# Semaphore recycling point, last low-part split in project_out_and_norm, and placement of the ahead low splits in the last routing head

A Trainium2 kernel in raw Bass, reviewed for correctness before it was run.

## The reference

~~~python
import jax, jax.numpy as jnp
from jax import lax
import numpy as np
D_MODEL = 1024
BATCH = 1
SEQ = 1024
DEPTH = 1
CHUNK = 64
HEAD_DIM = 64
NORM_EPS = 1e-6
SB_HEADS = 4
SB_BLOCK = 128
SWA_HEADS = 4
SWA_KV_HEADS = 2
SWA_GROUP = SWA_HEADS // SWA_KV_HEADS
SWA_WINDOW = 128
SWA_WINDOW_CHUNKS = SWA_WINDOW // CHUNK
GLA_HEADS = 4
GLA_DK = 64
GLA_DV = 128
GLA_GATE_RANK = 16
GLA_GATE_TAU = 16.0
SB_W = SB_HEADS * HEAD_DIM
SWA_QW = SWA_HEADS * HEAD_DIM
SWA_KVW = SWA_KV_HEADS * HEAD_DIM
GLA_KW = GLA_HEADS * GLA_DK
GLA_VW = GLA_HEADS * GLA_DV
MIX_W = SB_W + SWA_QW + GLA_VW
IN_SPLITS = (SB_W, SB_W, SB_W, SWA_QW, SWA_KVW, SWA_KVW, GLA_KW, GLA_KW, GLA_VW, GLA_VW, GLA_GATE_RANK)
IN_W = sum(IN_SPLITS)
PEER_HEADS = 8
PEER_KEYS = 128
PEER_EXPERTS = PEER_KEYS * PEER_KEYS
PEER_DQ = 256
PEER_TOPK = 16
PEER_TOKEN_BLOCK = 128
kernel_name = "hybrid_sb_swa_gla_peer_trunk"
F32 = jnp.float32
def rms_norm(x, gain):
    xf = x.astype(F32)
    y = xf * lax.rsqrt(jnp.mean(xf * xf, axis=-1, keepdims=True) + NORM_EPS)
    return (y * gain.astype(F32)).astype(x.dtype)
def alibi_slopes(n):
    return jnp.asarray(2.0 ** (-8.0 * np.arange(1, n + 1) / n), dtype=F32)
def stick_breaking_attention(q, k, v):
    B, S, H, d = q.shape
    scale = d ** -0.5
    outs = []
    for i in range(S // SB_BLOCK):
        q0, q1 = i * SB_BLOCK, (i + 1) * SB_BLOCK
        z = jnp.einsum('bthd,bshd->bhts', q[:, q0:q1], k[:, :q1], preferred_element_type=F32) * scale
        t_pos = q0 + jnp.arange(SB_BLOCK)[:, None]
        s_pos = jnp.arange(q1)[None, :]
        mask = s_pos < t_pos
        log_keep = jnp.where(mask, jax.nn.log_sigmoid(-z), 0.0)
        log_surv = lax.cumsum(log_keep, axis=3, reverse=True) - log_keep
        w = jnp.where(mask, jnp.exp(jax.nn.log_sigmoid(z) + log_surv), 0.0)
        outs.append(jnp.einsum('bhts,bshd->bthd', w.astype(v.dtype), v[:, :q1]))
    return jnp.concatenate(outs, axis=1)
def swa_sink_attention(q, k, v, g_q, g_k, sinks):
    B, S, _, d = q.shape
    nC = S // CHUNK
    L = SWA_WINDOW_CHUNKS * CHUNK
    q = rms_norm(q, g_q)
    k = rms_norm(k, g_k)
    qc = q.reshape(B, nC, CHUNK, SWA_KV_HEADS, SWA_GROUP, d)
    def band(x):
        xc = x.reshape(B, nC, CHUNK, SWA_KV_HEADS, d)
        parts = [jnp.pad(xc, ((0, 0), (o, 0), (0, 0), (0, 0), (0, 0)))[:, :nC]
                 for o in range(SWA_WINDOW_CHUNKS - 1, -1, -1)]
        return jnp.concatenate(parts, axis=2)
    kb, vb = band(k), band(v)
    logits = jnp.einsum('bnqhgd,bnkhd->bnhgqk', qc, kb, preferred_element_type=F32) * d ** -0.5
    qi = (SWA_WINDOW_CHUNKS - 1) * CHUNK + jnp.arange(CHUNK)
    kj = jnp.arange(L)
    dist = jnp.abs(qi[:, None] - kj[None, :]).astype(F32)
    slopes = alibi_slopes(SWA_HEADS).reshape(SWA_KV_HEADS, SWA_GROUP)
    bias = -slopes[:, :, None, None] * dist
    key_chunk = jnp.arange(nC)[:, None] - (SWA_WINDOW_CHUNKS - 1) + kj[None, :] // CHUNK
    valid = (key_chunk >= 0)[None, :, None, None, None, :]
    logits = jnp.where(valid, logits + bias, -jnp.inf)
    sink = jnp.broadcast_to(sinks.astype(F32).reshape(SWA_KV_HEADS, SWA_GROUP, 1, 1), logits.shape[:-1] + (1,))
    probs = jax.nn.softmax(jnp.concatenate([logits, sink], axis=-1), axis=-1)[..., :L]
    o = jnp.einsum('bnhgqk,bnkhd->bnqhgd', probs.astype(v.dtype), vb)
    return o.reshape(B, S, SWA_HEADS, d)
def gated_linear_attention(q, k, v, log_a):
    B, S, H, dk = q.shape
    dv = v.shape[-1]
    nC = S // CHUNK
    def chunks(x):
        return x.reshape(B, nC, CHUNK, H, x.shape[-1]).astype(F32)
    qc = chunks(q) * dk ** -0.5
    kc, vc = chunks(k), chunks(v)
    b = jnp.cumsum(chunks(log_a), axis=2)
    b_last = b[:, :, -1:]
    q_dec = qc * jnp.exp(b)
    k_inv = kc * jnp.exp(-b)
    k_end = kc * jnp.exp(b_last - b)
    causal = jnp.tril(jnp.ones((CHUNK, CHUNK), dtype=bool))
    a_intra = jnp.where(causal, jnp.einsum('bnthd,bnshd->bnhts', q_dec, k_inv), 0.0)
    o_intra = jnp.einsum('bnhts,bnshv->bnthv', a_intra, vc)
    chunk_decay = jnp.exp(b_last[:, :, 0])
    chunk_update = jnp.einsum('bnshd,bnshv->bnhdv', k_end, vc)
    def step(state, inp):
        decay, upd = inp
        return state * decay[..., None] + upd, state
    s0 = jnp.zeros((B, H, dk, dv), F32)
    _, s_prev = lax.scan(step, s0, (jnp.moveaxis(chunk_decay, 1, 0), jnp.moveaxis(chunk_update, 1, 0)))
    s_prev = jnp.moveaxis(s_prev, 0, 1)
    o_inter = jnp.einsum('bnthd,bnhdv->bnthv', q_dec, s_prev)
    return (o_intra + o_inter).reshape(B, S, H, dv).astype(v.dtype)
def hybrid_mixer(h, w_in, g_q, g_k, sinks, w_gla_a, b_gla_a, g_out, w_out):
    B, S, _ = h.shape
    proj = h @ w_in
    offsets = np.cumsum(IN_SPLITS)[:-1].tolist()
    (sb_q, sb_k, sb_v, swa_q, swa_k, swa_v,
     gla_q, gla_k, gla_v, gla_g, gla_lr) = jnp.split(proj, offsets, axis=-1)
    def heads(x, n):
        return x.reshape(B, S, n, -1)
    o_sb = stick_breaking_attention(heads(sb_q, SB_HEADS), heads(sb_k, SB_HEADS), heads(sb_v, SB_HEADS))
    o_swa = swa_sink_attention(heads(swa_q, SWA_HEADS), heads(swa_k, SWA_KV_HEADS),
                               heads(swa_v, SWA_KV_HEADS), g_q, g_k, sinks)
    log_a = jax.nn.log_sigmoid((gla_lr @ w_gla_a + b_gla_a).astype(F32)) / GLA_GATE_TAU
    o_gla = gated_linear_attention(heads(gla_q, GLA_HEADS), heads(gla_k, GLA_HEADS),
                                   heads(gla_v, GLA_HEADS), heads(log_a, GLA_HEADS))
    g_sb, g_swa, g_gla = jnp.split(g_out, [SB_W, SB_W + SWA_QW])
    o_sb = rms_norm(o_sb, g_sb.reshape(SB_HEADS, HEAD_DIM)).reshape(B, S, SB_W)
    o_swa = rms_norm(o_swa, g_swa.reshape(SWA_HEADS, HEAD_DIM)).reshape(B, S, SWA_QW)
    o_gla = rms_norm(o_gla, g_gla.reshape(GLA_HEADS, GLA_DV)).reshape(B, S, GLA_VW) * jax.nn.silu(gla_g)
    return jnp.concatenate([o_sb, o_swa, o_gla], axis=-1) @ w_out
def peer_block(hb, w_q, keys, u, v):
    T = hb.shape[0]
    K = PEER_TOPK
    q = (hb @ w_q).reshape(T, PEER_HEADS, 2, PEER_DQ // 2)
    s = jnp.einsum('thpd,pkd->thpk', q, keys, preferred_element_type=F32)
    top_s, top_i = lax.top_k(s, K)
    cand_s = (top_s[:, :, 0, :, None] + top_s[:, :, 1, None, :]).reshape(T, PEER_HEADS, K * K)
    cand_i = (top_i[:, :, 0, :, None] * PEER_KEYS + top_i[:, :, 1, None, :]).reshape(T, PEER_HEADS, K * K)
    best_s, pos = lax.top_k(cand_s, K)
    idx = jnp.take_along_axis(cand_i, pos, axis=-1)
    g = jax.nn.softmax(best_s, axis=-1)
    act = jax.nn.gelu(jnp.einsum('thkd,td->thk', u[idx], hb, preferred_element_type=F32), approximate=False)
    return jnp.einsum('thk,thkd->td', (g * act).astype(v.dtype), v[idx])
def peer_ffn(h, w_q, keys, u, v):
    B, S, D = h.shape
    hf = h.reshape(-1, PEER_TOKEN_BLOCK, D)
    y = lax.map(lambda hb: peer_block(hb, w_q, keys, u, v), hf)
    return y.reshape(B, S, D)
def setup_inputs(seed: int = 0) -> dict:
    key = jax.random.key(seed)
    ks = jax.random.split(key, 20)
    n = jax.random.normal
    L, D = DEPTH, D_MODEL
    return {
        "x": n(ks[0], (BATCH, SEQ, D), F32),
        "c": n(ks[1], (BATCH, D), F32),
        "w_ada": n(ks[2], (L, D, 6 * D), F32) * (0.3 * D ** -0.5),
        "b_ada": n(ks[3], (L, 6 * D), F32) * 0.01,
        "g_norm_mix": 1.0 + 0.02 * n(ks[4], (L, D), F32),
        "w_in": n(ks[5], (L, D, IN_W), F32) * D ** -0.5,
        "g_q": 1.0 + 0.02 * n(ks[6], (L, HEAD_DIM), F32),
        "g_k": 1.0 + 0.02 * n(ks[7], (L, HEAD_DIM), F32),
        "sinks": 0.5 * n(ks[8], (L, SWA_HEADS), F32),
        "w_gla_a": n(ks[9], (L, GLA_GATE_RANK, GLA_KW), F32) * GLA_GATE_RANK ** -0.5,
        "b_gla_a": 0.01 * n(ks[10], (L, GLA_KW), F32),
        "g_mix_out": 1.0 + 0.02 * n(ks[11], (L, MIX_W), F32),
        "w_out": n(ks[12], (L, MIX_W, D), F32) * MIX_W ** -0.5,
        "g_norm_ffn": 1.0 + 0.02 * n(ks[13], (L, D), F32),
        "w_peer_q": n(ks[14], (L, D, PEER_HEADS * PEER_DQ), F32) * D ** -0.5,
        "peer_keys": n(ks[15], (L, 2, PEER_KEYS, PEER_DQ // 2), F32) * (PEER_DQ // 2) ** -0.5,
        "peer_u": n(ks[16], (L, PEER_EXPERTS, D), F32) * D ** -0.5,
        "peer_v": n(ks[17], (L, PEER_EXPERTS, D), F32),
    }
def reference(x, c, w_ada, b_ada, g_norm_mix, w_in, g_q, g_k, sinks, w_gla_a, b_gla_a,
              g_mix_out, w_out, g_norm_ffn, w_peer_q, peer_keys, peer_u, peer_v):
    c_act = jax.nn.silu(c)
    for l in range(DEPTH):
        mod = (c_act @ w_ada[l] + b_ada[l])[:, None, :]
        shift1, scale1, gate1, shift2, scale2, gate2 = jnp.split(mod, 6, axis=-1)
        h = rms_norm(x, g_norm_mix[l]) * (1.0 + scale1) + shift1
        x = x + gate1 * hybrid_mixer(h, w_in[l], g_q[l], g_k[l], sinks[l], w_gla_a[l], b_gla_a[l],
                                     g_mix_out[l], w_out[l])
        h = rms_norm(x, g_norm_ffn[l]) * (1.0 + scale2) + shift2
        x = x + gate2 * peer_ffn(h, w_peer_q[l], peer_keys[l], peer_u[l], peer_v[l])
    return x
_drawn_inputs = setup_inputs
def setup_inputs(seed=0):
    import zlib
    import numpy as np
    out = dict(_drawn_inputs(seed))
    spreads = {}
    factors = {'b_ada': 3.414,
     'g_norm_mix': 6.988,
     'g_q': 8.0,
     'g_k': 8.0,
     'sinks': 8.0,
     'w_gla_a': 3.623,
     'b_gla_a': 64.0,
     'g_mix_out': 21.594,
     'g_norm_ffn': 26.198}
    for name, (base, spread) in spreads.items():
        noise = np.random.default_rng([zlib.crc32(name.encode()), seed]).standard_normal(out[name].shape)
        drawn = base * np.exp(spread * noise) if base else spread * noise
        out[name] = __import__('jax').numpy.asarray(drawn.astype(out[name].dtype))
    for name, factor in factors.items():
        out[name] = (out[name] * factor).astype(out[name].dtype)
    return out
~~~

## The kernel before

This version passed the check below.

Parts that the change does not touch are left out, as marked.

~~~python
from contextlib import ExitStack
import numpy as np
import concourse.bass as bass
from concourse import mybir
F32 = mybir.dt.float32
F32R = mybir.dt.float32r
BF16 = mybir.dt.bfloat16
U32 = mybir.dt.uint32
ALU = mybir.AluOpType
ACT = mybir.ActivationFunctionType
AX = mybir.AxisListType
LINE = 512
P = 128
T = 1024
NT = T // P
D = 1024
KD = D // P
HALF = 512
EPS = 1e-6
HD = 64
H = 4
DV = 128
CHUNK = 64
NC = T // CHUNK
RANK = 16
TAU = 16.0
PH = 8
KEYS = 128
TOPK = 16
NEG = -1.0e30
SOFT_LINEAR = 30.0
NFM = 8
TMW = 256
NTM = 7
TM_SBV, TM_SWQ, TM_SWK, TM_SWV, TM_GV, TM_GG = 0, 256, 512, 640, 768, 1280
QKG = 6
SWA_ORDER = (0, 2, 1, 3)
NA = 4
NB_TILES = NT - NA
TA = NA * P
TBD = NB_TILES * P
PICKS = P * NA
class Steps:
    def __init__(self, eng, sem):
        self.eng, self.sem, self.n = eng, sem, 0
    def link(self, ins):
        self.n += 1
        ins.then_inc(self.sem, 1)
        self.eng.wait_ge(self.sem, self.n)
TAKEN = []
def recycle(nc):
    nc.clear_and_free_semaphores(list(TAKEN))
    TAKEN.clear()
    nc.all_engine_barrier()
EXP_AND_LN = 6
def load_exp_and_ln(nc):
    nc.scalar.add_instruction(mybir.InstLoadActFuncSet(
        name=nc.get_next_instruction_name(), engine=mybir.EngineType.Activation, ins=[], outs=[],
        act_func_set_id=EXP_AND_LN))
def allocators(nc, ctx):
    def sb(name, shape, dt=F32):
        return ctx.enter_context(nc.sbuf_tensor(name, shape, dt, align_bytes=LINE if dt is F32R else 32))
    def ps(name, shape, dt=F32):
        return ctx.enter_context(nc.psum_tensor(name, shape, dt))
    def sem(name):
        TAKEN.append(nc.alloc_semaphore(name))
        return TAKEN[-1]
    return sb, ps, sem
class Norm:
    def __init__(self, nc, ctx, k, src, which, hi, lo, tag):
        sb, ps, sem = allocators(nc, ctx)
        self.nc, self.k, self.src, self.which, self.hi, self.lo = nc, k, src, which, hi, lo
        self.x = sb(tag + "x", [P, 4, D])
        self.square = sb(tag + "square", [P, D])
        self.ssq = sb(tag + "ssq", [P, NT])
# ... lines 76 to 82 left out
        (self.ssq_ready, self.std_ready, self.rstd_ready, self.normed, self.turned_ready, self.full_ready,
         self.hi_ready, self.lo_ready, self.eps_ready) = map(
            sem, [tag + n for n in ("ssq_ready", "std_ready", "rstd_ready", "normed", "turned_ready", "full_ready",
                                    "hi_ready", "lo_ready", "eps_ready")])
    def columns(self, parts, n):
        per = NT // len(parts)
        return parts[n // per][:, :, n % per * P:(n % per + 1) * P]
# ... lines 90 to 102 left out
    def split_high(self, act, n):
        act.wait_ge(self.full_ready, n + 1)
        self.nc.scalar.activation(self.columns(self.hi, n), self.full[:, n % 2], ACT.Copy).then_inc(self.hi_ready, 1)
    def prepare(self, dve):
        self.nc.vector.memset(self.eps[:], EPS).then_inc(self.eps_ready, 1)
# ... lines 108 to 116 left out
    def modulate(self, dve, n):
# ... lines 118 to 124 left out
        last.then_inc(self.full_ready, 1)
    def split_low(self, pool, n):
        pool.wait_ge(self.hi_ready, n + 1)
        self.nc.gpsimd.tensor_tensor(self.columns(self.lo, n), self.full[:, n % 2],
                                     self.columns(self.hi, n).bitcast(F32), ALU.subtract).then_inc(self.lo_ready, 1)
    def turn(self, pe, n):
        pe.wait_ge(self.normed, n + 1)
# ... lines 132 to 151 left out
    def on_gpsimd(self, pool):
        for n in range(NT):
            self.split_low(pool, n)
def adaln_and_norm(nc, k, d, constants, hi, lo):
    with ExitStack() as ctx:
        sb, ps, sem = allocators(nc, ctx)
        norm = Norm(nc, ctx, k, d["x"], 0, (hi,), (lo,), "n1_")
        HJ = KD // 2
        BUF = 4
# ... lines 161 to 253 left out
def project_in(nc, k, d, hi, lo, fm, tm, wide_row):
    with ExitStack() as ctx:
# ... lines 256 to 260 left out
        HJ = KD // 2
        BUFS = 4
        late = [(m, h) for m in (2, 5, 4, 3) for h in range(2)]
        LAST = len(late) * KD
# ... lines 265 to 272 left out
        ADD_AT, LOG_AT, SCAN_AT, EXP_AT, SCALE_AT = 3, 5, 9, 10, 11
# ... lines 274 to 287 left out
        PAIRS = NTM // 2
        jobs = [("lr", 0, RANK)] + [("fm", j, P) for j in range(NFM)] \
            + [("pair", j, TMW) for j in range(2 * PAIRS)] + [("tm", NTM - 1, TMW)]
        ACT_JOBS = NFM + 1
# ... lines 292 to 325 left out
        with nc.Block(no_gpsimd_drain=True) as block:
# ... lines 327 to 382 left out
            def _(dve):
# ... lines 384 to 398 left out
                def take(i):
# ... lines 400 to 403 left out
                    if m in (2, 5):
                        gate = (k.gate1, k.gate2)[which][:, at]
                        nc.vector.tensor_tensor(gate, gate, row, ALU.subtract).then_inc(row_taken, 1)
                    elif m == 3:
                        nc.vector.tensor_tensor(k.shift[:, which, js], k.b_col[:, m, js], row[:, 0:HJ],
                                                ALU.subtract).then_inc(row_taken, 1)
                    else:
                        s.link(nc.vector.tensor_tensor(column[:], k.b_col[:, m, js], row[:, 0:HJ], ALU.subtract))
                        nc.vector.scalar_tensor_tensor(k.scale[:, which, js], column[:], 1.0, k.g_col[:, which, js],
                                                       ALU.add, ALU.mult).then_inc(row_taken, 1)
# ... lines 414 to 435 left out
                for n, (kind, j, wide) in enumerate(jobs):
# ... lines 437 to 440 left out
                    nc.vector.tensor_tensor(wlo[:, 0:KD * wide], raw[:, n % 2, 0:KD * wide],
                                            whi[:, n % 2, 0:KD * wide].bitcast(F32), ALU.subtract).then_inc(lo_ready, 1)
                    if 2 <= n < len(late) + 2:
                        take(n - 2)
# ... lines 445 to 458 left out
            def _(pe):
# ... lines 460 to 481 left out
                for n, (kind, j, wide) in enumerate(jobs):
# ... lines 483 to 489 left out
                    if kind == "pair":
                        wh = whi[:, n % 2].rearrange("p (j k c) -> p k j c", j=2, c=TMW)
                        wl = wlo[:].rearrange("p (j k c) -> p k j c", j=2, c=TMW)
                        low_half, last_half = KD // 2 * (j % 2), j % 2 == 1
                        for i, t in enumerate(turns):
                            at = slice(t * P, (t + 1) * P)
# ... lines 496 to 502 left out
                            for kk in range(KD // 2):
                                for a in (hi, lo):
                                    nc.tensor.matmul(bank(t), a[:, low_half + kk, at], wh[:, kk],
                                                     start=not last_half and kk == 0 and a is hi, stop=False)
                        pe.wait_ge(lo_ready, n + 1)
                        for i, t in enumerate(turns):
                            at = slice(t * P, (t + 1) * P)
                            for kk in range(KD // 2):
                                mm = nc.tensor.matmul(bank(t), hi[:, low_half + kk, at], wl[:, kk], start=False,
                                                      stop=last_half and kk == KD // 2 - 1)
                            if i == NT - 1:
# ... lines 514 to 542 left out
def stick_breaking(nc, k, d, fm, tm, o, w_out, clear):
    units = [(h, j) for h in range(H) for j in range(NT - 1, -1, -1)]
    REST = slice(H * HD, D)
    SQRT_AT = NT + 1
    SCALE_AT = SQRT_AT + 3
    assert SCALE_AT + 2 * NT <= len(units)
    DEPTH = 3
# ... lines 550 to 762 left out
def sliding_window(nc, k, d, tm, o):
    W2 = 2 * P
    with ExitStack() as ctx:
# ... lines 766 to 769 left out
        logit = sb("sw_logit", [P, 2, H, W2])
        top = sb("sw_top", [P, 2, H])
        below = sb("sw_below", [P, 2, H])
        less_sinks = sb("sw_less_sinks", [P, H])
# ... lines 774 to 792 left out
        with nc.Block(no_gpsimd_drain=True) as block:
# ... lines 794 to 828 left out
            def _(dve):
# ... lines 830 to 842 left out
                for m in range(NT):
# ... lines 844 to 847 left out
                    s.link(nc.vector.scalar_tensor_tensor(logit[:, b, :, cols(m)], raw[:, :, cols(m)],
                                                          float(HD) ** -0.5, bias[:, :, cols(m)], ALU.mult, ALU.add))
                    nc.vector.tensor_reduce(top[:, b], logit[:, b, :, cols(m)], AX.X, ALU.max).then_inc(raw_taken, 1)
                    dve.wait_ge(raw_taken, m + 1)
                    if m >= 2:
                        dve.wait_ge(es_ready, m - 1)
                    s.link(nc.vector.scalar_tensor_tensor(below[:, b], top[:, b], -1.0, less_sinks[:], ALU.mult, ALU.min))
                    nc.vector.tensor_tensor(shifted[:, b], sinks[:], below[:, b], ALU.add).then_inc(logit_ready, 1)
                    if m >= 2:
# ... lines 857 to 1056 left out
def split_in_place(nc, ctx, name, shape, side="left"):
    start = -(-nc.sbuf_base // LINE) * LINE
    raw = ctx.enter_context(nc.sbuf_tensor(name, shape, F32, side=side, align_bytes=LINE))
    low = nc.alloc_sbuf_tensor_at(name + "_low", shape, F32R, offset=nc.sbuf_top if side == "right" else start)
    return raw, low
class Clear:
    PIECES = 8
# ... lines 1064 to 1084 left out
def project_out_and_norm(nc, k, d, o, w_out, x1, his, los, load_ahead):
    with ExitStack() as ctx:
        sb, ps, sem = allocators(nc, ctx)
        SLOTS = 3
        PIECES = 4
        KQ = KD // PIECES
# ... lines 1091 to 1102 left out
        turned_ready, hi_ready, lo_ready, whi_ready, wlo_ready, y_ready, gated_ready, x1_ready, stored, \
            ssq_ready, std_ready, rstd_ready, normed, turned2_ready, full_ready, hi2_ready, lo2_ready, eps_ready \
            = map(sem, ("po_turned_ready", "po_hi_ready", "po_lo_ready", "po_whi_ready", "po_wlo_ready", "po_y_ready",
                        "po_gated_ready", "po_x1_ready", "po_stored", "n2_ssq_ready", "n2_std_ready", "n2_rstd_ready",
# ... lines 1107 to 1109 left out
        def rows(a, t):
            return a[t * P:(t + 1) * P, :]
        def columns(parts, t):
            return parts[t // NA][:, :, t % NA * P:(t % NA + 1) * P]
        def slot(t):
            return x[:, t % SLOTS]
        def blocks(t):
            return x[:, t % SLOTS].rearrange("p (k c) -> p k c", k=KD)
        with nc.Block(no_gpsimd_drain=True) as block:
            @block.sync
            def _(sp):
                w_out.load(sp, 1, raw[1])
                for t in range(NT):
                    if t >= SLOTS:
                        sp.wait_ge(lo2_ready, t - SLOTS + 1)
                    sp.dma_start(slot(t), rows(d["x"], t)).then_inc(x_in[t % SLOTS], 16)
                load_ahead(sp)
            @block.gpsimd
            def _(pool):
                def store(t):
                    pool.wait_ge(x1_ready, ends[t] + 1)
                    pool.dma_start(rows(x1, t), o[:, t]).then_inc(stored, 16)
                def split_low(t):
                    pool.wait_ge(hi2_ready, t + 1)
                    nc.gpsimd.tensor_tensor(columns(los, t), blocks(t), columns(his, t).bitcast(F32),
                                            ALU.subtract).then_inc(lo2_ready, 1)
                for p in range(0, NT, 2):
                    store(p)
                    store(p + 1)
                    split_low(p)
                    split_low(p + 1)
                pool.wait_ge(stored, 16 * NT)
            @block.scalar
            def _(act):
                def split_w(s, q):
                    if q == 0:
                        act.wait_ge(w_out.arrived[s], 16)
                    at = slice(q * KQ, (q + 1) * KQ)
                    nc.scalar.activation(whi[:, s, at], raw[s][:, at], ACT.Copy).then_inc(whi_ready, 1)
                def split_high(t):
                    act.wait_ge(turned_ready, t + 1)
                    if t >= 2:
                        act.wait_ge(y_ready, ends[t - 2] + 1)
                    nc.scalar.activation(hi[:, t % 2], turned[:, t % 2], ACT.Copy).then_inc(hi_ready, 1)
                def deviation(t):
                    act.wait_ge(x1_ready, ends[t] + 1)
                    nc.scalar.activation(slot(t), o[:, t], ACT.Square, accum_out=ssq[:, t:t + 1]).then_inc(ssq_ready, 1)
                    act.wait_ge(ssq_ready, t + 1)
                    nc.scalar.activation(std[:, t:t + 1], ssq[:, t:t + 1], ACT.Sqrt, bias=eps[:, 0:1],
                                         scale=1.0 / D).then_inc(std_ready, 1)
                def modulated_high(t):
                    act.wait_ge(full_ready, t + 1)
                    nc.scalar.activation(columns(his, t), blocks(t), ACT.Copy).then_inc(hi2_ready, 1)
                split_w(0, 0)
                split_high(0)
# ... lines 1165 to 1181 left out
            def _(dve):
                def split_w(s, q):
                    dve.wait_ge(whi_ready, PIECES * s + q + 1)
                    at = slice(q * KQ, (q + 1) * KQ)
                    nc.vector.tensor_tensor(wlo[s][:, at], raw[s][:, at], whi[:, s, at].bitcast(F32),
                                            ALU.subtract).then_inc(wlo_ready, 1)
                def split_low(t):
                    dve.wait_ge(hi_ready, t + 1)
                    if t >= 2:
                        dve.wait_ge(y_ready, ends[t - 2] + 1)
                    nc.vector.tensor_tensor(lo[:, t % 2], turned[:, t % 2], hi[:, t % 2].bitcast(F32),
                                            ALU.subtract).then_inc(lo_ready, 1)
                def residual(n):
                    s, t = units[n]
# ... lines 1196 to 1206 left out
                def modulate(t):
                    dve.wait_ge(turned2_ready, t + 1)
                    for j in range(KD):
                        last = nc.vector.tensor_scalar(blocks(t)[:, j], turned2[:, j], k.scale[:, 1, j:j + 1],
                                                       k.shift[:, 1, j:j + 1], ALU.mult, ALU.add)
                    last.then_inc(full_ready, 1)
                nc.vector.memset(eps[:], EPS).then_inc(eps_ready, 1)
                split_w(0, 0)
                split_low(0)
                for q in range(1, PIECES):
                    split_w(0, q)
                split_low(1)
                for q in range(PIECES):
                    split_w(1, q)
                for p in range(0, NT, 2):
                    for b in range(2):
                        residual(2 * p + b)
                        if p:
                            modulate(p - 2 + b)
                    for b in range(2):
                        residual(2 * p + 2 + b)
                        if p + b + 2 < NT:
                            split_low(p + b + 2)
                        normalise(p + b)
                modulate(NT - 2)
                modulate(NT - 1)
            @block.tensor
            def _(pe):
                def turn(t):
                    if t >= 2:
                        pe.wait_ge(lo_ready, t - 1)
                    for j in range(KD):
                        mm = nc.tensor.transpose(turned[:, t % 2, j], o[:, t, j * P:(j + 1) * P], k.ident[:])
                    mm.then_inc(turned_ready, 1)
                def turn_normed(t):
                    pe.wait_ge(normed, t + 1)
                    if t:
                        pe.wait_ge(full_ready, t)
                    for j in range(KD):
                        mm = nc.tensor.transpose(turned2[:, j], slot(t)[:, j * P:(j + 1) * P], k.ident[:])
                    mm.then_inc(turned2_ready, 1)
                turn(0)
                turn(1)
                for n, (s, t) in enumerate(units):
                    if s == 0:
                        pe.wait_ge(lo_ready, t + 1)
                    if n >= 2:
                        pe.wait_ge(gated_ready, n - 1)
# ... lines 1255 to 1269 left out
PER_HEAD = 12
LEAD = 4
class Ahead:
# ... lines 1273 to 1298 left out
    def split_high(self, act, n, c, turn, first):
# ... lines 1300 to 1302 left out
        self.nc.scalar.activation(self.uhi[:, c], self.u[:, c], ACT.Copy).then_inc(self.uhi_ready, 1)
    def split_low(self, dve, n, c, first):
        dve.wait_ge(self.uhi_ready, n + 1)
        if not first:
# ... lines 1307 to 1329 left out
class ExpertInputs:
    def __init__(self, nc, ctx, d):
        sem = allocators(nc, ctx)[2]
        def sb(name, shape, dt=F32):
            return ctx.enter_context(nc.sbuf_tensor(name, shape, dt, side="right", align_bytes=LINE if dt is F32R else 32))
# ... lines 1335 to 1362 left out
class RouteInputs:
    def __init__(self, nc, ctx, d):
# ... lines 1365 to 1367 left out
        self.w_in, self.const_in = nc.alloc_semaphore("ro_w_in"), nc.alloc_semaphore("ro_const_in")
# ... lines 1369 to 1372 left out
def route(nc, k, d, hi, lo, sparse, acts, scratch, inputs, stream):
    ROWS = 3
    SHORT = 4
    WIDE = ROWS * TOPK
    CAND = WIDE + (TOPK - ROWS) * SHORT
    assert all((a + 1) * (b + 1) > TOPK for a in range(ROWS, TOPK) for b in range(SHORT, TOPK))
    LOWEST = -3.0e38
    with ExitStack() as ctx:
# ... lines 1381 to 1391 left out
        qT = sb("ro_qT", [P, 2, T])
        score = sb("ro_score", [P, 2, NT, KEYS])
        rest = sb("ro_rest", [P, NT, KEYS])
        top = sb("ro_top", [P, 2, NT, TOPK])
        top_at = sb("ro_top_at", [P, 2, NT, TOPK], U32)
        top_key = sb("ro_top_key", [P, 2, NT, TOPK], BF16)
        cand = sb("ro_cand", [P, NT, CAND])
# ... lines 1399 to 1419 left out
        TAIL = range(PH * PER_HEAD, KEYS)
        with nc.Block(no_gpsimd_drain=True) as block:
# ... lines 1422 to 1444 left out
            def _(pool):
                elements = scratch[:].rearrange("a i t -> (a i t)").unsqueeze(1)
                places = dense_place[:].rearrange("p q t -> p (q t)")
                def split(h, p):
                    pool.wait_ge(hi_ready, 2 * h + p + 1)
                    nc.gpsimd.tensor_tensor(wlo[:, p], raw[:, p], whi[:, p].bitcast(F32),
                                            ALU.subtract).then_inc(lo_ready, 1)
                def place_gates(h):
                    pool.wait_ge(dense_ready, h + 1)
# ... lines 1454 to 1475 left out
            def _(pe):
                pe.wait_ge(const_in, 32)
                def queries(h, p, first):
                    pe.wait_ge(hi_ready, 2 * h + p + 1)
                    if not first or p:
                        pe.wait_ge(qT_ready, 2 * h + p)
                    for s in range(2):
# ... lines 1483 to 1492 left out
                def scores(h, p, first):
                    pe.wait_ge(qT_ready, 2 * h + p + 1)
                    if not first or p:
                        pe.wait_ge(score_ready, 2 * h + p)
                    for t in range(NT):
# ... lines 1498 to 1520 left out
            def _(act):
# ... lines 1522 to 1524 left out
                def head(h, first, last):
# ... lines 1526 to 1530 left out
                    def scores(p):
                        act.wait_ge(s_ready, 2 * h + p + 1)
                        if not first:
                            act.wait_ge(score_used, h)
                        nc.scalar.activation(score[:, p], s_ps[:], ACT.Copy).then_inc(score_ready, 1)
                    def chunks(pair):
                        for c in range(2):
# ... lines 1538 to 1573 left out
            def _(dve):
                def gates(h, link, low_half):
                    dve.wait_ge(exp_ready, h + 1)
                    link(nc.vector.tensor_reduce(total[:], shifted[:], AX.X, ALU.add))
# ... lines 1578 to 1589 left out
                    for t in range(NB_TILES):
                        shape = [P, TOPK, h * TOPK]
                        same = equal[:, 0:TOPK * h * TOPK].rearrange("p (a b) -> p a b", a=TOPK)
                        link(nc.vector.tensor_tensor(same, dense_expert[:, t, at].unsqueeze(2).to_broadcast(shape),
                                                     dense_expert[:, t, earlier].unsqueeze(1).to_broadcast(shape),
                                                     ALU.is_equal))
                        low_half()
                        link(nc.vector.tensor_tensor(same, same, gate[:, NA + t, earlier].unsqueeze(1).to_broadcast(shape),
                                                     ALU.mult))
                        link(nc.vector.tensor_reduce(before[:, t], same, AX.X, ALU.add))
                    nc.vector.tensor_tensor(dense_gate[:, :, at], gate[:, NA:, at], before[:], ALU.add).then_inc(dense_ready, 1)
                def head(h, first, final=False):
                    low = [2 if first else LEAD]
                    def low_half(count=1):
                        for _ in range(count):
                            n = low[0]
                            ahead.split_low(dve, PER_HEAD * h + n, n % 2, False)
                            low[0] += 1
                    def top16(values, at, source, left, lows, ending=0):
                        for i in range(2):
                            src = left if i else source
                            part = slice(8 * i, 8 * i + 8)
                            for t in range(NT):
                                last = nc.vector.max(values[:, t, part], src[:, t])
                            low_half(lows)
                            link(last)
                            for t in range(NT):
                                last = nc.vector.max_index(at[:, t, part], values[:, t, part], src[:, t])
                            if i == 0:
                                for t in range(NT):
                                    last = nc.vector.match_replace(left[:, t], values[:, t, part], src[:, t], LOWEST)
                            low_half(lows or ending)
                            link(last)
                    if not first:
                        gates(h - 1, link, low_half)
                        if h == 1:
                            low_half(4)
                    dve.wait_ge(score_ready, 2 * h + 2)
                    dve.nop(nofuse=True)
                    for p in range(2):
                        top16(top[:, p], top_at[:, p], score[:, p], rest, 1 if first or not p else 0)
                    nc.vector.tensor_copy(top_key[:], top_at[:]).then_inc(score_used, 1)
                    for part, a, z, wide in ((cand[:, :, 0:WIDE], 0, ROWS, TOPK), (cand[:, :, WIDE:], ROWS, TOPK, SHORT)):
                        last = nc.vector.tensor_tensor(part.rearrange("p t (a b) -> p t a b", b=wide),
                                                       top[:, 0, :, a:z].unsqueeze(3).to_broadcast([P, NT, z - a, wide]),
                                                       top[:, 1, :, 0:wide].unsqueeze(2).to_broadcast([P, NT, z - a, wide]),
                                                       ALU.add)
                    link(last)
                    top16(best, best_at, cand, cand_rest, 1 if first else 0, 0 if first else 1)
                    nc.vector.tensor_scalar(half_at[:, 0], best_at[:], 4, None, ALU.logical_shift_right)
                    nc.vector.tensor_scalar(half_at[:, 1], best_at[:], 2, None, ALU.logical_shift_right)
                    link(nc.vector.tensor_scalar(mask[:], best_at[:], float(WIDE), float(TOPK - SHORT), ALU.is_lt, ALU.mult))
                    nc.vector.tensor_scalar(mask[:], mask[:], SHORT - 1, None, ALU.bitwise_or)
                    nc.vector.tensor_copy(half[:, 0], half_at[:, 0])
                    link(nc.vector.tensor_scalar(short_row[:], half_at[:, 1], float(ROWS - WIDE // SHORT), None, ALU.add))
                    nc.vector.tensor_tensor(shifted[:], best[:], best[:, :, 0:1].to_broadcast([P, NT, TOPK]),
                                            ALU.subtract).then_inc(shifted_ready, 1)
                    nc.vector.tensor_tensor(half[:, 0], half[:, 0], short_row[:], ALU.max)
                    link(nc.vector.tensor_tensor(half_at[:, 1], best_at[:], mask[:], ALU.bitwise_and))
                    link(nc.vector.tensor_copy(half[:, 1], half_at[:, 1]))
                    for p, dst in ((0, first_key), (1, second_key)):
                        low_half(3 if final else 1)
                        link(nc.vector.tensor_tensor(pick[:], half[:, p].unsqueeze(3).to_broadcast([P, NT, TOPK, TOPK]),
                                                     iota[:].unsqueeze(1).unsqueeze(1).to_broadcast([P, NT, TOPK, TOPK]),
                                                     ALU.is_equal))
                        link(nc.vector.tensor_tensor(pick[:], pick[:],
                                                     top_key[:, p].unsqueeze(2).to_broadcast([P, NT, TOPK, TOPK]),
                                                     ALU.mult))
                        link(nc.vector.tensor_reduce(dst[:, :, bass.ds(h * TOPK, TOPK)], pick[:], AX.X, ALU.add))
                    assert low[0] == PER_HEAD + LEAD + (4 if final else 0), low
                for c in range(2):
                    ahead.split_low(dve, c, c, True)
                links = [0]
                def link(ins):
                    links[0] += 1
                    ins.then_inc(vec, 1)
                    dve.wait_ge(vec, links[0])
                    dve.nop(nofuse=True)
                dve.wait_ge(const_in, 32)
                dve.wait_ge(token_ready, 1)
                for h in range(PH):
                    head(h, h == 0, h == PH - 1)
                low = [PH * PER_HEAD + LEAD + 4]
                def low_half():
                    ahead.split_low(dve, low[0], low[0] % 2, False)
                    low[0] += 1
                low_half()
                gates(PH - 1, link, low_half)
                while low[0] < KEYS - 2:
                    low_half()
                nc.vector.scalar_tensor_tensor(expert[:], second_key[:, 0:NA], float(KEYS), first_key[:, 0:NA],
                                               ALU.mult, ALU.add).then_inc(expert_ready, 1)
# ... lines 1682 to 1687 left out
                for n in range(KEYS - 2, KEYS):
                    ahead.split_low(dve, n, n % 2, False)
                dve.wait_ge(ahead.dots_ready, KEYS - 1)
                stream.low_u(dve, 0, 0)
RING = 8
def experts(nc, k, d, hi, lo, total, scratch, acts, sparse, x1, result, stream):
    CH = KEYS
    ST = CH // 2
    NY = 2 * NB_TILES
    HELD = NY // 4
    ADDED = NY - HELD
    PER = PICKS // ST
    assert PER == RING
    with ExitStack() as ctx:
# ... lines 1702 to 1737 left out
        with nc.Block(no_gpsimd_drain=True) as block:
            @block.sync
            def _(sp):
# ... lines 1741 to 1749 left out
                def stage(s, b, first, last):
                    for c in range(2):
                        n = 2 * s + c
                        if not last:
                            sp.wait_ge(ulo_ready, n + 3)
                            stream.load_u(sp, n + 4, c)
                        if not last or n + 2 < CH:
                            sp.wait_ge(weighted, n + 1)
                            load_g(n + 2, c)
# ... lines 1759 to 1796 left out
            def _(pe):
# ... lines 1798 to 1817 left out
                def outputs(s, b, part, opens, closes):
                    pe.wait_ge(wlo_ready, 2 * s + 2)
                    pe.wait_ge(vlo_ready, 2 * s + 2)
                    for n in range(3 * part, 3 * part + 3):
                        if n == 3 * part + 2:
                            product(held[:, part], b, part, opens, closes).then_inc(held_ready, 1)
                            pe.wait_ge(y_added, ADDED * s + n - 1)
                        elif not opens or n >= 2:
                            pe.wait_ge(y_added, ADDED * s + n - 1)
                        product(y[:, n % 2], b, HELD + n, True, True).then_inc(y_ready, 1)
                def stage(s, b, first, last):
                    for c in range(2):
                        dot_products(2 * s + c, c, first and b == 0)
                        if not first or b:
                            outputs(s - 1, 1 - b, c, first, False)
                run(pe, stage)
# ... lines 1834 to 1836 left out
            def _(act):
# ... lines 1838 to 1840 left out
                def multiply(s, b, j, first):
                    i, h = j // 2, j % 2
                    act.wait_ge(row_in[i], 16 * s + 16)
                    act.wait_ge(pick_weighted, s + 1)
                    if not first or j >= 2:
                        act.wait_ge(row_added, 2 * PER * s + j - 1)
                    nc.scalar.activation(prod[:, h], ring[:, i, h * HALF:(h + 1) * HALF], ACT.Copy,
# ... lines 1848 to 1850 left out
                def stage(s, b, first, last):
# ... lines 1852 to 1856 left out
                    for c in range(2):
# ... lines 1858 to 1864 left out
                        if not first:
                            products(c, 0, 1)
                        if not last or n + 2 < CH:
                            split_u(n + 2, c, s + 1)
                        if not first:
# ... lines 1870 to 1877 left out
            def _(dve):
# ... lines 1879 to 1916 left out
                def stage(s, b, first, last):
# ... lines 1918 to 1927 left out
                    for c in range(2):
# ... lines 1929 to 1943 left out
                        rows(c, 0, 1)
                        if not last or n + 2 < CH:
                            low_u(n + 2, c)
                        rows(c, 1, 2)
# ... lines 1948 to 1979 left out
class Sparse:
    def __init__(self, nc, ctx):
        def sb(name, shape, dt=F32):
            return ctx.enter_context(nc.sbuf_tensor(name, shape, dt, side="right"))
# ... lines 1984 to 1987 left out
def trunk(nc, d, out):
    TAKEN.clear()
    x1 = nc.dram_tensor("x1_scratch", [T, D], F32)
    gates = nc.dram_tensor("gate_scratch", [KEYS, P, TBD], F32)
    acts = nc.dram_tensor("act_scratch", [KEYS, P, TA], F32)
    with ExitStack() as ctx:
# ... lines 1994 to 1996 left out
        k.shift, k.scale = sb("shift", [P, 2, KD]), sb("scale", [P, 2, KD])
        k.gate2 = sb("gate2", [P, D])
        with ExitStack() as mix:
            def sbm(name, shape, dt=F32):
                return mix.enter_context(nc.sbuf_tensor(name, shape, dt, side="right"))
            k.gate1 = sbm("gate1", [P, D])
            k.c_act, k.b_col, k.g_col = sbm("c_act", [P, KD]), sbm("b_col", [P, 6, KD]), sbm("g_col", [P, 2, KD])
            k.late_column = sbm("late_column", [P, KD // 2])
            names = ("ident", "neg_tri", "neg_ones", "sb_far", "sb_near")
            with ExitStack() as parts:
                sbp = allocators(nc, parts)[0]
                k.neg_tri, k.neg_ones, k.sb_far, k.sb_near = (sbp(n, [P, P]) for n in names[1:])
                constants = tuple(zip((k.ident, k.neg_tri, k.neg_ones, k.sb_far, k.sb_near), names))
                with ExitStack() as normed:
                    hi, lo = (normed.enter_context(nc.sbuf_tensor(n, [P, KD, T], F32R, side="right", align_bytes=LINE))
                              for n in ("h_hi", "h_lo"))
                    adaln_and_norm(nc, k, d, constants, hi, lo)
                    fm = sbp("fm", [P, NFM, T])
                    tm = sbp("tm", [P, NT, NTM * TMW])
                    wide_row = sbp("wide_row", [P, T])
                    project_in(nc, k, d, hi, lo, fm, tm, wide_row)
                o = sbm("mix_out", [P, NT, D])
                clear = Clear(nc, parts, gates)
                gated_linear(nc, k, d, fm, tm, wide_row, o, clear)
                k.mix_gain = sbp("mix_gain", [P, D])
                w_out = OutWeights(d, split_in_place(nc, mix, "w_out_first", [P, KD, HALF], "right"), [sem(f"w_out_arrived{s}") for s in range(2)])
                sliding_window(nc, k, d, tm, o)
                stick_breaking(nc, k, d, fm, tm, o, w_out, clear)
            hi_b, lo_b = sb("h2_hi_b", [P, KD, TBD], F32R), sb("h2_lo_b", [P, KD, TBD], F32R)
            picks = ctx.enter_context(ExitStack())
            sbp = allocators(nc, picks)[0]
            hi_a, lo_a = sbp("h2_hi_a", [P, KD, TA], F32R), sbp("h2_lo_a", [P, KD, TA], F32R)
            routing = picks.enter_context(ExitStack())
            first = RouteInputs(nc, routing, d)
            project_out_and_norm(nc, k, d, o, w_out, x1, (hi_a, hi_b), (lo_a, lo_b), first.load)
        recycle(nc)
        sparse = Sparse(nc, ctx)
        stream = ExpertInputs(nc, ctx, d)
        route(nc, k, d, (hi_a, hi_b), (lo_a, lo_b), sparse, acts, gates, first, stream)
        routing.close()
        picks.close()
        total = sb("total", [P, NT, D])
        experts(nc, k, d, hi_b, lo_b, total, gates, acts, sparse, x1, out, stream)
def _layout(inputs):
    def rep(a, shape):
        return np.ascontiguousarray(np.broadcast_to(a, shape))
    def col(a):
        return np.ascontiguousarray(np.asarray(a).reshape(-1, P).T)
    x = {n: np.asarray(a) for n, a in inputs.items()}
    order = np.array(SWA_ORDER)
    w_in = x["w_in"][0]
    cuts = np.cumsum([0, 256, 256, 256, 256, 128, 128, 256, 256, 512, 512, RANK])
    sb_q, sb_k, sb_v, sw_q, sw_k, sw_v, gl_q, gl_k, gl_v, gl_g, gl_r = (
        w_in[:, a:b] for a, b in zip(cuts[:-1], cuts[1:]))
    sw_q = sw_q.reshape(D, H, HD)[:, order].reshape(D, H * HD)
    def blocks(w, wide):
        return np.ascontiguousarray(w.reshape(KD, P, -1, wide).transpose(2, 1, 0, 3).reshape(-1, P, KD * wide))
    b_ada = x["b_ada"][0].reshape(6, D)
# ... lines 2055 to 2061 left out
    return {
# ... lines 2063 to 2066 left out
        "g_norm_col": np.ascontiguousarray(np.stack([col(x["g_norm_mix"][0]), col(x["g_norm_ffn"][0])], 1)),
        "w_in_fm": blocks(np.concatenate([sb_q, sb_k, gl_q, gl_k], 1), P),
        "w_in_lr": blocks(gl_r, RANK)[0],
        "w_in_tm": blocks(np.concatenate([sb_v, sw_q, sw_k, sw_v, gl_v, gl_g], 1), TMW),
        "qk_gain_rep": rep(np.stack([x["g_q"][0]] * 4 + [x["g_k"][0]] * 2)[None], (P, 6, HD)),
        "swa_bias": bias.astype(f),
# ... lines 2073 to 2086 left out
def kernel(**inputs):
# ... lines 2088 to 2091 left out
    for name, a in _layout(inputs).items():
        arrays[name + "_dram"] = a = np.ascontiguousarray(a)
        d[name] = nc.dram_tensor(name + "_dram", a.shape, mybir.dt.from_np(a.dtype), kind="ExternalInput").ap()
    out = nc.dram_tensor("out_dram", (T, D), F32, kind="ExternalOutput").ap()
# ... lines 2096 to 2099 left out
~~~

## The change

The change shortens the seams around the routing phase. Semaphores of the first two phases are now cleared right after `project_in`, so no clear and no extra barrier stand between `project_out_and_norm` and `route`. The last `split_low` of the second norm moves from GpSimd to the Vector engine, so tiles 6 and 7 are split in parallel. In the last routing head, four of the low splits of expert rows move from the pick loop into the second `top16`, where TensorE has no queries left and can use them sooner.

~~~diff
--- before.py
+++ after.py
@@ -50,9 +50,8 @@
 TAKEN = []
 def recycle(nc):
     nc.clear_and_free_semaphores(list(TAKEN))
     TAKEN.clear()
-    nc.all_engine_barrier()
 EXP_AND_LN = 6
 def load_exp_and_ln(nc):
     nc.scalar.add_instruction(mybir.InstLoadActFuncSet(
         name=nc.get_next_instruction_name(), engine=mybir.EngineType.Activation, ins=[], outs=[],
@@ -1136,9 +1135,10 @@
                 for p in range(0, NT, 2):
                     store(p)
                     store(p + 1)
                     split_low(p)
-                    split_low(p + 1)
+                    if p + 2 < NT:
+                        split_low(p + 1)
                 pool.wait_ge(stored, 16 * NT)
             @block.scalar
             def _(act):
                 def split_w(s, q):
@@ -1229,8 +1229,11 @@
                             split_low(p + b + 2)
                         normalise(p + b)
                 modulate(NT - 2)
                 modulate(NT - 1)
+                dve.wait_ge(hi2_ready, NT)
+                nc.vector.tensor_tensor(columns(los, NT - 1), blocks(NT - 1), columns(his, NT - 1).bitcast(F32),
+                                        ALU.subtract)
             @block.tensor
             def _(pe):
                 def turn(t):
                     if t >= 2:
@@ -1626,9 +1629,9 @@
                             low_half(4)
                     dve.wait_ge(score_ready, 2 * h + 2)
                     dve.nop(nofuse=True)
                     for p in range(2):
-                        top16(top[:, p], top_at[:, p], score[:, p], rest, 1 if first or not p else 0)
+                        top16(top[:, p], top_at[:, p], score[:, p], rest, 1 if first or final or not p else 0)
                     nc.vector.tensor_copy(top_key[:], top_at[:]).then_inc(score_used, 1)
                     for part, a, z, wide in ((cand[:, :, 0:WIDE], 0, ROWS, TOPK), (cand[:, :, WIDE:], ROWS, TOPK, SHORT)):
                         last = nc.vector.tensor_tensor(part.rearrange("p t (a b) -> p t a b", b=wide),
                                                        top[:, 0, :, a:z].unsqueeze(3).to_broadcast([P, NT, z - a, wide]),
@@ -1647,9 +1650,9 @@
                     nc.vector.tensor_tensor(half[:, 0], half[:, 0], short_row[:], ALU.max)
                     link(nc.vector.tensor_tensor(half_at[:, 1], best_at[:], mask[:], ALU.bitwise_and))
                     link(nc.vector.tensor_copy(half[:, 1], half_at[:, 1]))
                     for p, dst in ((0, first_key), (1, second_key)):
-                        low_half(3 if final else 1)
+                        low_half()
                         link(nc.vector.tensor_tensor(pick[:], half[:, p].unsqueeze(3).to_broadcast([P, NT, TOPK, TOPK]),
                                                      iota[:].unsqueeze(1).unsqueeze(1).to_broadcast([P, NT, TOPK, TOPK]),
                                                      ALU.is_equal))
                         link(nc.vector.tensor_tensor(pick[:], pick[:],
@@ -2014,8 +2017,9 @@
                     fm = sbp("fm", [P, NFM, T])
                     tm = sbp("tm", [P, NT, NTM * TMW])
                     wide_row = sbp("wide_row", [P, T])
                     project_in(nc, k, d, hi, lo, fm, tm, wide_row)
+                recycle(nc)
                 o = sbm("mix_out", [P, NT, D])
                 clear = Clear(nc, parts, gates)
                 gated_linear(nc, k, d, fm, tm, wide_row, o, clear)
                 k.mix_gain = sbp("mix_gain", [P, D])
@@ -2028,9 +2032,8 @@
             hi_a, lo_a = sbp("h2_hi_a", [P, KD, TA], F32R), sbp("h2_lo_a", [P, KD, TA], F32R)
             routing = picks.enter_context(ExitStack())
             first = RouteInputs(nc, routing, d)
             project_out_and_norm(nc, k, d, o, w_out, x1, (hi_a, hi_b), (lo_a, lo_b), first.load)
-        recycle(nc)
         sparse = Sparse(nc, ctx)
         stream = ExpertInputs(nc, ctx, d)
         route(nc, k, d, (hi_a, hi_b), (lo_a, lo_b), sparse, acts, gates, first, stream)
         routing.close()
~~~

## The check

The check is the build for the chip, then a run in the instruction-level simulator with its race detector on. The run must end, and the outputs must be finite and agree with the reference within bounds. The ways it can end:

A. it passes
B. a data race: two accesses to the same memory (SBUF, PSUM or DRAM) that nothing orders, a PSUM bank conflict among them
C. a semaphore race: a wait that different increments can meet, or an increment or clear that is not ordered with a wait and can change what the wait sees
D. deadlock or hang: instructions wait on each other for ever, whether the build finds the cycle, the simulator stops, or the run times out
E. NaN or inf turns up in an output or on the way
F. wrong values: finite, but they differ from the reference by more than the check allows
G. a read of memory that was never written or still holds another tile's data, or an access out of bounds
H. the build refuses the kernel: no space, an operand or instruction that the hardware rules do not allow, or a check of the builder such as low-precision accumulation
I. the chip stops the program with an error

## The review, before the run

**Semaphore recycling (least trusted, with the last head).** `recycle` now ends after `TAKEN.clear()`, with no `all_engine_barrier()`.
- Clear against earlier waits: the list holds only the `adaln_and_norm` and `project_in` semaphores, plus any taken at the top of `trunk`. The end of `project_in`'s Block separates their waits from the clear, as the old call relied on the end of `project_out_and_norm`'s Block. `w_out_arrived`, `Clear`, and later names are taken afterwards.
- Clear against later increments: this depends on when freed numbers are handed out again. If `gated_linear` got them at once, its first increments would be unordered with the clear.
- If freed numbers go behind the unused ones, they come back only around `route`. Everything up to `project_out_and_norm` fitted without recycling before. The Block ends of four phases then order the clear. The move to an earlier place makes sense only under that allocator, but the allocator is not shown.
- Supply: everything from `gated_linear` to `experts` must now fit together. The build would refuse otherwise, and the counts are not fully visible.

**Missing barrier before `route`.** `lo` tile 6 is still written by Pool, and nothing waits for that `lo2_ready` increment. The Block end must cover it. `Norm.on_gpsimd` also ends on a Pool `split_low` whose result `project_in` reads in the next Block. No closing wait is visible there, so the same seam appears to be relied on already. DMA stores are covered by `pool.wait_ge(stored, 16 * NT)`.

**Last split on VectorE.**
- `dve.wait_ge(hi2_ready, NT)` follows `modulate(NT - 1)` in DVE order. ACT's eighth `modulated_high` needs only `full_ready` 8, already issued, so there is no cycle.
- `blocks(7)` is slot 1. `his` tile 7 is complete at `hi2_ready` 8. Pool reads slot 0 and writes tile 6, which is disjoint.
- `lo2_ready` now reaches 7. The visible waiter is SP, `t - SLOTS + 1`, at most 5 for t = 7.
- The DVE instruction has no increment; the Block end orders it for `route`.
- Operands, shapes and the F32R output are those of the Pool version. DVE already writes F32R in `split_w`, so values are unchanged.

**Low-split counts in `route`.**
- An ordinary head makes 4 calls in gates (or `low_half(4)` for h = 1), 4 for p = 0, 0 for p = 1, 2 for best, and 2 for picks. That is 12, from 4 to 16.
- The first head makes 4 + 4 + 4 + 2 = 14, from 2 to 16.
- The final head was 4 + 4 + 0 + 2 + 6 = 16 and is now 4 + 4 + 4 + 2 + 2 = 16. The assert holds at 20, and the tail start of 104 is unchanged.
- `n % 2` and the order of n are unchanged, so buffer alternation is unchanged.

**Cycle in the last head.**
- Base is 84. Before `shifted_ready` reaches 8, DVE formerly split up to n = 97; it now splits up to n = 101.
- `split_low` waits for `uhi_ready` n + 1, so ACT must perform `split_high(101)` before it blocks on the last exp's `shifted_ready`. TensorE must also have done the dot products up to about 99.
- If ACT places that exp directly after head 7's chunks, with highs only up to 97, the two engines wait for each other for ever. If it comes after two tail pairs, highs reach 101 and it just fits.
- The old spot was safe in either of these two cases, because those four splits followed `shifted_ready`. The tail order on ACT is not shown, so this stays open.
- PE's final-head scores do not depend on the moved splits. `score_used` 8 has no later score copy waiting for it.

**Other risks.** No new tile, PSUM bank or index appears. Nothing new is read unwritten: the producers of `uhi` and `his` are awaited. Arithmetic is the same, so NaN or drift is unlikely.

The recycling move and the exact count of 16 look worked out against the allocator and the schedule. The two open points remain the reuse order of freed semaphores and ACT's exp position.

Chances: A 56%, B 5%, C 16%, D 15%, E 1%, F 2%, G 1%, H 3%, I 1%.

Forecast: A

## The result

The version failed with a semaphore race.

~~~text
SemaphoreRace: SP (I-2381) increments semaphore 102:gl_in from 0 to 16 but is not ordered after Pool (I-2377), which cleared it: on hardware the increment may land before that and be discarded.
~~~

## The repair

A later version passed the same check. Against the failing version:

~~~diff
--- before.py
+++ after.py
@@ -43,19 +43,21 @@
 class Steps:
     def __init__(self, eng, sem):
         self.eng, self.sem, self.n = eng, sem, 0
     def link(self, ins):
         self.n += 1
         ins.then_inc(self.sem, 1)
         self.eng.wait_ge(self.sem, self.n)
 TAKEN = []
 def recycle(nc):
+    cleared = [s.num for s in TAKEN]
     nc.clear_and_free_semaphores(list(TAKEN))
+    nc.reset_free_semaphores([n for n in nc.free_semaphores if n not in cleared] + cleared)
     TAKEN.clear()
 EXP_AND_LN = 6
 def load_exp_and_ln(nc):
     nc.scalar.add_instruction(mybir.InstLoadActFuncSet(
         name=nc.get_next_instruction_name(), engine=mybir.EngineType.Activation, ins=[], outs=[],
         act_func_set_id=EXP_AND_LN))
 def allocators(nc, ctx):
     def sb(name, shape, dt=F32):
         return ctx.enter_context(nc.sbuf_tensor(name, shape, dt, align_bytes=LINE if dt is F32R else 32))
@@ -1132,18 +1134,19 @@
                     pool.wait_ge(hi2_ready, t + 1)
                     nc.gpsimd.tensor_tensor(columns(los, t), blocks(t), columns(his, t).bitcast(F32),
                                             ALU.subtract).then_inc(lo2_ready, 1)
                 for p in range(0, NT, 2):
                     store(p)
                     store(p + 1)
                     split_low(p)
                     if p + 2 < NT:
                         split_low(p + 1)
+                pool.wait_ge(lo2_ready, NT - 1)
                 pool.wait_ge(stored, 16 * NT)
             @block.scalar
             def _(act):
                 def split_w(s, q):
                     if q == 0:
                         act.wait_ge(w_out.arrived[s], 16)
                     at = slice(q * KQ, (q + 1) * KQ)
                     nc.scalar.activation(whi[:, s, at], raw[s][:, at], ACT.Copy).then_inc(whi_ready, 1)
                 def split_high(t):
~~~

## Which parts matter

Each of these was run through the same check:

- only the part of the repair at lines 52 to 53 (from `nc.clear_and_free_semaphores(list(TAKEN))`) of the failing version: failed with a data race ("RaceCondition: Single-core race (core 0) / READ(h2_lo_b) without proper synchronization with prior op WRITE(h2_lo_b) which is Pool instruction #158, but this READ is only synchronized with Pool instructions through #157. / Prior Instruction I-4611 :  PL TensorTensor wait:S[n2_hi_ready]>=6 out=[dt.float32r@h2_lo_b_set+128:[[4096, 128], [512, 8], [1, 128]]] in=[dt.float32@po_x_set+2048:[[3072, 128], [1, 1024]], dt.float32@h2_hi_b_set+128:[[4096, 128], [512, 8], [1, 128]]] op=AluOpType.subtract  update:S[n2_lo_ready]++1")
- only the part of the repair at lines 1141 to 1141 (from `pool.wait_ge(stored, 16 * NT)`) of the failing version: failed with a semaphore race, as before

## Why

**The fault.** `recycle` lost its `nc.all_engine_barrier()` and its call moved from before `route` to directly after `project_in`. What remains is a clear, executed by Pool, with nothing that makes another engine wait for it.

The clear also frees the numbers. The next phase is `gated_linear(nc, k, d, fm, tm, wide_row, o, clear)`, which takes semaphores of its own. The message shows that one of them, `gl_in`, was number 102, a number Pool (I-2377) had just cleared. So freed numbers could be handed out again at once.

**How the message comes about.**
- SP and Pool both leave `project_in`.
- Pool goes on to the clear. SP goes on to a load in `gated_linear` that raises `gl_in` from 0 to 16 (I-2381).
- No semaphore or barrier makes SP wait for Pool. The 16 may land first, and the clear then wipes it out.

In the version before, `recycle` ran later and ended in a barrier, so no engine could use a freed number before the clear was done.

**The first part of the repair.** `cleared = [s.num for s in TAKEN]` and the `reset_free_semaphores` line put the freed numbers behind all other free ones. `gated_linear` then draws numbers that this clear does not touch. Run alone, this part removed the semaphore race and a data race appeared. Without it, the other part failed with the semaphore race as before. So these two lines decide case C.

It is a cure, not a silenced check, because clear and increment no longer share a number. The clear is still not fenced from `gated_linear`. Safety rests on freed numbers coming round only after some other ordering. How many numbers are free is not shown; the passing run shows the order suffices here.

**The second fault, behind the first.** The `recycle` call removed before `route`, with its clear and its barrier, had also covered Pool's last writes to `lo`. Pool now makes seven `split_low` calls, tiles 0 to 6. The largest visible wait on their count is SP's `sp.wait_ge(lo2_ready, t - SLOTS + 1)`, which at t = 7 is 5. That covers tiles 0 to 4.

The message of the first run of parts fits this count. Its write waits for `n2_hi_ready` at 6, reads `po_x_set+2048` (slot 2) and writes `h2_lo_b_set+128` (second column block). That is t = 5: 5 + 1 = 6, 5 % 3 = 2, 5 % 4 = 1. The read was ordered only through Pool instruction #157, one short of this write. By the same count tile 6 is uncovered too.

The phase's Block is opened with `no_gpsimd_drain=True`, which is the likely reason that its end does not finish Pool's work. `pool.wait_ge(lo2_ready, NT - 1)` makes Pool wait for all seven before it leaves. This is a cure. Run alone it does not touch case C, but the pass needs both parts.

**Not involved.** The split of tile 7 on VectorE and the moved low splits in the last routing head stand unchanged in the version that passed.

**Not settled.** The allocator's code is not shown. Restoring the barrier at the end of `recycle` in its new place should also order the clear against `gl_in`, but not the `lo` writes before `route`; that is not run. Whether the old clear or the old barrier ordered those writes is not separated by any run.

## On a chip

Yes: the tool's message says that on hardware the increment may land before the clear and be discarded. A wait for the full count of `gl_in`, not shown in the printed code, could then go unmet. The Trainium skill's page "Trainium Architecture — The Big Picture" says that engines run their own instruction streams and synchronise only through semaphores, so nothing on the chip adds the missing order. By the same page, the uncovered Pool writes of `lo` could let `route` read old data.

## The review in hindsight

The review named the cause and left it as an open point. It wrote "If `gated_linear` got them at once, its first increments would be unordered with the clear", and then set against it "The move to an earlier place makes sense only under that allocator, but the allocator is not shown". The first half infers the allocator's order from the edit's being reasonable. The code shown has no line in `recycle` that sets where freed numbers go, and no fence between the clear and `gated_linear`. With the order unknown, the deleted barrier was the only visible protection. C got 16% against 56% for A.

The second seam went the same way: "The Block end must cover it" was assumed. The Block is visibly opened with `no_gpsimd_drain=True`. The review itself had the count, a wait of at most 5 against seven Pool increments, but wrote it down under the VectorE split and did not set it against this seam. It spoke of tile 6; tile 5 was uncovered as well. The precedent it drew from `Norm.on_gpsimd` could not be verified, since parts of `adaln_and_norm` are left out.

The suspected cycle in the last head did not occur in the later version, which keeps those lines and passed. The recount to 16 splits was sound.

## What to carry to other kernels

When a barrier after a semaphore clear is removed, treat every freed number as reusable at once unless a line of code puts it later, and in either case look for what orders its next increment after the clear. A removed barrier may also have ordered data. For each engine, count its last increments in the phase against the highest value anyone waits for, and do not let the end of a Block opened with `no_gpsimd_drain=True` stand in for a wait on Pool's writes.
